# A change to a kernel

A Trainium2 kernel in raw Bass. Each change is traced through the code before it is run; then its result is given, and at the end why.

## The inputs

From the reference program:

~~~python
D_MODEL = 1024
BATCH = 1
SEQ = 256
DEPTH = 2
HEAD_DIM = 64
NSA_HEADS = 4
DIFF_HEADS = 4
FOX_HEADS = 8
NSA_WIDTH = NSA_HEADS * HEAD_DIM
DIFF_WIDTH = DIFF_HEADS * HEAD_DIM
FOX_WIDTH = FOX_HEADS * HEAD_DIM
MIX_WIDTH = NSA_WIDTH + DIFF_WIDTH + FOX_WIDTH
NSA_KV_HEADS = 1
NSA_GROUP = NSA_HEADS // NSA_KV_HEADS
NSA_BRANCHES = 3
CMP_BLOCK = 32
CMP_STRIDE = 16
CMP_HIDDEN = 256
SLC_BLOCK = 64
SLC_TOPK = 16
WINDOW = 512
DIFF_QK_DIM = HEAD_DIM // 2
DIFF_V_DIM = HEAD_DIM
D_FF = 2752
PLE_DIM = 256
ROPE_THETA = 10000.0
QUERY_BLOCK = 128
SLC_QUERY_BLOCK = 32
LN_EPS = 1e-5
NEG_BIG = -1e30
DEEPNORM_ALPHA = (2.0 * DEPTH) ** 0.25
DEEPNORM_BETA = (8.0 * DEPTH) ** -0.25
IN_SPLITS = (
    NSA_WIDTH,
    6 * NSA_KV_HEADS * HEAD_DIM,
    NSA_BRANCHES * NSA_HEADS,
    2 * DIFF_HEADS * DIFF_QK_DIM,
    2 * DIFF_HEADS * DIFF_QK_DIM,
    DIFF_HEADS * DIFF_V_DIM,
    FOX_WIDTH, FOX_WIDTH, FOX_WIDTH,
    FOX_HEADS,
)
IN_COLS = sum(IN_SPLITS)
N_MOD = 9
def setup_inputs(seed=0):
    out = dict(first_inputs(seed))
    for name, value in second_inputs(seed + 1).items():
        if name != "x":
            out[name + "_2"] = value
    return out
def setup_inputs(seed=0):
    import zlib
    import numpy as np
    out = dict(_drawn_inputs(seed))
    spreads = {}
    factors = {'fox_b_f': 51.448,
     'nsa_pos_k': 200.0,
     'nsa_pos_v': 200.0,
     'nsa_phi_k1': 28.798,
     'nsa_phi_k2': 28.361,
     'diff_lambda': 5.678,
     'diff_subln_g': 176.418,
     'ple_b_gate': 22.853,
     'conv_pw1_b_2': 8.0,
     'conv_dw_b_2': 6.09,
     'conv_ln_g_2': 3.005,
     'conv_ln_b_2': 8.0,
     'conv_pw2_b_2': 5.129,
     'attn_sink_2': 8.0,
     'nsa_phi_v1': 3.256,
     'nsa_phi_v2': 2.95}
    for name, (base, spread) in spreads.items():
        noise = np.random.default_rng([zlib.crc32(name.encode()), seed]).standard_normal(out[name].shape)
        drawn = base * np.exp(spread * noise) if base else spread * noise
        out[name] = __import__('jax').numpy.asarray(drawn.astype(out[name].dtype))
    for name, factor in factors.items():
        out[name] = (out[name] * factor).astype(out[name].dtype)
    return out
~~~

## The kernel

This version passes the check below. Parts that the changes do not touch are left out, as marked.

~~~python
import math
from contextlib import ExitStack
import numpy as np
import concourse.bass as bass
from concourse import mybir
P = 128
D = 1024
KT = D // P
S = 256
ST = S // P
DEPTH = 2
FF = 2816
# ... lines 13 to 21 left out
CMP_BLOCK, CMP_STRIDE = 32, 16
NC = (S - CMP_BLOCK) // CMP_STRIDE + 1
HID = 256
# ... lines 25 to 31 stand in the diff
F32 = mybir.dt.float32
F32R = mybir.dt.float32r
ALU = mybir.AluOpType
# ... lines 35 to 37 left out
PROJ_SCALE = [1.0, 1.0, 64 ** -0.5, 32 ** -0.5, 1.0, 64 ** -0.5, 64 ** -0.5, 1.0, 1.0]
V_SLC, V_WIN, V_DIFF, V_FOX, V_ALL = 0, 64, 128, 384, 896
def columns():
# ... lines 41 to 47 stand in the diff
                   (f"fox_b{l}", 1), (f"lam{l}", 4 * 32), (f"subln{l}", 64),
                   (f"ada_b{l}", NMOD * KT), (f"norm_g{l}", 3 * KT)]
    at, place = 0, {}
# ... lines 51 to 54 left out
def lay_constants(inp):
    place, width = columns()
    c = np.zeros((P, width), np.float32)
    def put(name, a, rows=slice(0, P)):
        s, w = place[name]
        c[rows, s:s + w] = a
# ... lines 61 to 71 left out
    def rope_tables(name, dim, pos):
# ... lines 73 to 76 left out
        put(f"{name}_sin", np.sin(ang) * sign)
# ... lines 78 to 81 left out
    inv = (np.float32(10000.0) ** (-np.arange(16, dtype=np.float32) / np.float32(16))).astype(np.float32)
    t = np.arange(S)
    where = np.where((p % 64 < 32)[:, None], (t // 64)[None, :], (t % 64)[None, :]).astype(np.float32)
    ang = where * inv[p % 16][:, None]
    put("ax_cos", np.cos(ang))
    put("ax_sin", np.sin(ang) * np.where(p % 32 < 16, -1.0, 1.0)[:, None])
    seen = (ends[None, None, :] <= np.arange(S).reshape(ST, P).T[:, :, None])
    put("cmp_add", np.where(seen, 0.0, NEG).reshape(P, ST * NC))
# ... lines 90 to 96 stand in the diff
    put("final_g", cols(inp["final_g_2"]))
    put("sink", np.broadcast_to(inp["attn_sink_2"].reshape(1, 16), (P, 16)))
    put("conv_w", inp["conv_dw_w_2"][0].reshape(TAPS, KT, P).transpose(2, 1, 0).reshape(P, KT * TAPS))
    put("conv_b", cols(inp["conv_dw_b_2"][0]))
    put("conv_ln_g", cols(inp["conv_ln_g_2"][0]))
    put("conv_ln_b", cols(inp["conv_ln_b_2"][0]))
    put("pw1_b", cols(inp["conv_pw1_b_2"][0]))
    put("pw2_b", cols(inp["conv_pw2_b_2"][0]))
    for l in range(DEPTH):
        put(f"ln_g{l}", cols(inp["ln_g"][l]))
        put(f"ln_b{l}", cols(inp["ln_b"][l]))
        put(f"ple_b{l}", cols(inp["ple_b_gate"][l]))
        put(f"pos{l}", inp["nsa_pos_k"][l].T, slice(0, 64))
# ... lines 110 to 118 left out
def stream():
# ... lines 120 to 244 left out
        elif kind in ("down", "rows"):
# ... lines 246 to 278 left out
class Seen:
    def __init__(self):
        self.at = {}
    def __call__(self, sem, n=1):
        self.at[sem.name] = self.at.get(sem.name, 0) + n
        return self.at[sem.name]
    def now(self, sem):
        return self.at.get(sem.name, 0)
def build(nc, weights, consts, norms, x_in, tokens_in, ctx_in, out, n_quarters):
# ... lines 288 to 290 left out
    with ExitStack() as stack:
        def sb(name, shape, dt=F32):
            return stack.enter_context(nc.sbuf_tensor(name, shape, dt))
        def sem(name):
            return stack.enter_context(nc.semaphore(name))
        ps = stack.enter_context(nc.psum_tensor("ps", [P, 8, 512], F32))
# ... lines 297 to 307 left out
        std = sb("std", [P, 512])
# ... lines 309 to 311 left out
        mod_a = sb("mod_a", [P, 3, KT, 2])
# ... lines 313 to 336 left out
        rms = sb("rms", [P, 8])
        moments = sb("moments", [P, ST, 2, 6])
# ... lines 339 to 345 stand in the diff
            return flat[:, start:start + n].rearrange(f"p ({names}) -> p {names}", **dict(zip("abcd", shape)))
        def carve(start, *shape):
# ... lines 348 to 352 left out
        heads = carve(8960, ST, D)
# ... lines 354 to 360 left out
        square = hidden
        wide = hidden[:, KT:2 * KT, :]
        conv_in = carve(0, KT, 2, S + 2 * PAD)
        conv_out = carve(KT * 2 * (S + 2 * PAD), KT, 512)
# ... lines 365 to 369 left out
        def c(name, rows=slice(0, P)):
            s, w = place[name]
            return cst[rows, s:s + w]
# ... lines 373 to 397 left out
        stat_ready = sem("stat_ready")
        y_ready = sem("y_ready")
# ... lines 400 to 405 stand in the diff
        in_ready = sem("in_ready")
        sig_ready = sem("sig_ready")
# ... lines 408 to 499 left out
        def fills_before(l, n):
            return GROUPS * l + 6 * n + (4 if (n, l) != (2, 1) else 6)
        def has_fill(n, l):
            return (n, l) != (2, 1)
# ... lines 504 to 512 left out
            at = S + k % 2 * P
            return x[:, 4 * t + k // 2, at:at + P]
        def turned_x(k):
# ... lines 516 to 521 stand in the diff
            return [(k, h, cols) for k in range(KT) for h, cols in enumerate(halves(T))]
        ROPED = (T_KSLC, T_NQ, T_DQ, T_DK)
        FOXES = (T_FQ, T_FQ + 2, T_FK, T_FK + 2)
# ... lines 525 to 589 left out
        class PE:
# ... lines 591 to 609 left out
            def mm(self, out, lhsT, rhs, first, last, **kw):
                return nc.tensor.matmul(out, lhsT, rhs, start=first, stop=last, **kw)
# ... lines 612 to 701 left out
            def rows_product(self, n, lhs, ready):
                def product(t, a, f, w, first, last):
                    rows = slice(t * P, t * P + P)
# ... lines 705 to 713 left out
                ready(n - 2)
                ready(n - 1)
# ... lines 716 to 723 left out
                            m.then_inc(y_ready, 1)
            def stat(self, T, bank, ready, src, k):
                self.pe.wait_ge(ready, self.seen(ready))
# ... lines 727 to 741 stand in the diff
                if self.turns:
                    self.pe.wait_ge(cols_taken, self.turns)
                self.turns += 1
                self.pe.wait_ge(rows_taken, self.turns)
                for i in range(4):
                    m = self.mm(ps[:, bank, 2 * i:2 * i + 2], row_buf[:, i * P:i * P + P], c("row_sel"), True, True)
# ... lines 748 to 753 stand in the diff
                    w = self.raw_quarter()
                    strip = slice(32 * (k % 4), 32 * (k % 4) + 32)
                    self.done(self.mm(ps[strip, rows, :], cs[:, k, :], w, k < 4, k >= 4))
                self.fills += 1
            def stream(self, n, bank=5):
                self.pe.wait_ge(masks_ready, 3)
                for _ in range(n):
                    self.mm(ps[:, bank, :], r(ident_r[:]), r(low_r[:].unsqueeze(1).broadcast_to([P, 4, P])), True, True, skip_group_check=True)
            def fills_out(self):
                if self.fills:
                    self.pe.wait_ge(rows_taken, self.fills)
                if self.turns:
                    self.pe.wait_ge(cols_taken, self.turns)
            def post_norm(self, scale, eps, g, b):
# ... lines 768 to 771 left out
                self.fill(2, 3)
# ... lines 773 to 780 left out
                    m = turn(1, k)
                    if k % 2 == 1:
                        m.then_inc(x_turned, 1)
# ... lines 784 to 796 stand in the diff
                self.group([(ps[:, d, 0:S], True) for d in range(4)], S, coming=coming)
                w = [self.raw_quarter() for _ in range(4)]
                p = self.raw_quarter()
                for k in range(2):
                    for a in range(2):
                        for i in range(4):
                            d = 4 * a + i
                            m = self.mm(y_tile(S, d), w[2 * k + a][:, i * P:i * P + P], p[:, k * S:k * S + S], k == 0 and d % 2 == 0, k == 1,
                                        skip_group_check=True)
                        m.then_inc(quarter_done, 2 if k and a else 1)
                for d in range(4, KT):
                    self.pe.wait_ge(sig_ready, self.seen.now(sig_ready) + d - 3)
# ... lines 809 to 813 left out
            def mixer(self, l):
# ... lines 815 to 834 left out
                def swap(t, name, bank):
                    self.mm(ps[:, bank, :], c(name), proj[:, t:t + 2, :], True, True).then_inc(swapped, 1)
                def phi(part):
                    for n in range(4 * part, 4 * part + 4):
                        w = self.raw_quarter()
                        for i in range(2):
                            at = 32 * (2 * (n % 2) + i)
                            m = self.mm(ps[at:at + 32, 6, 0:HID], block_kv[:, 2 * n + i, :], w[:, i * HID:i * HID + HID], n < 2, n >= CMP_BLOCK // 2 - 2,
                                        skip_group_check=True)
# ... lines 844 to 867 left out
                self.mm(ps[0:32, 6, HID:2 * HID], c("sel32"), phi_s, True, True).then_inc(phi_summed, 1)
# ... lines 869 to 923 left out
                def scores(first):
# ... lines 925 to 931 left out
                    for m in range(2):
                        for n, (a, b) in enumerate(((high_at, high_at), (low_at, high_at), (high_at, low_at))):
                            for j in pair:
                                qt, kt, p0, wd, _, _ = JOBS[j][1][m]
                                rows = slice(p0, p0 + wd)
                                self.mm(ps[:, score_bank(j), m * S:m * S + kw], r(a(qt)[rows, 0, own]), r(b(kt)[rows, 0, 0:kw]),
                                        m == 0 and n == 0, False, skip_group_check=True)
                    for j in pair:
                        for m in range(2):
                            p0, wd, _, fh = JOBS[j][1][m][2:]
                            rows = slice(p0, p0 + wd)
                            if fh is not None:
                                self.mm(ps[:, score_bank(j), m * S:m * S + kw], r(pick_r[rows, fh:fh + 1].broadcast_to([64, P])), r(forget_r[rows, 0:kw]),
                                        False, False, skip_group_check=True)
                    for j in pair:
                        both = ps[:, score_bank(j), :].rearrange("p (m k) -> p m k", m=2)[:, :, t * P:kw]
                        self.mm(both, r(ident_r[:]), r(low_r[:].unsqueeze(1).broadcast_to([P, 2, P])), False, True,
                                skip_group_check=True).then_inc(score_ready, 1)
# ... lines 950 to 953 left out
                pe.wait_ge(out_taken, seen.now(out_taken))
# ... lines 955 to 1010 left out
            def conv(self):
                pe, seen = self.pe, self.seen
                coming = self.coming_input(512)
                for n in range(KT):
                    if n >= 2:
                        pe.wait_ge(conv_taken, seen.now(conv_taken) + n - 1)
                    for a in range(2):
                        self.group([(ps[:, 2 * (n % 2) + g, :], True) for g in range(2)], 512, coming=coming if n == 0 else None, halves=(a,))
                        self.fill(6, 7)
                seen(conv_taken, KT)
                self.fill(6, 7)
                self.fill(6, 7)
# ... lines 1023 to 1030 stand in the diff
                for d in range(2, KT):
                    self.tile(y_tile(512, d), 512)
                    self.follow(512, d)
            def attention(self):
                pe, seen = self.pe, self.seen
                i0 = seen.now(in_ready)
                seen(in_ready, 2 * KT)
                self.group([(ps[:, 0, 0:S], True), (ps[:, 0, S:512], False)], S, coming=[i0 + 2 * k + 1 for k in range(KT)])
                pe.wait_ge(in_ready, seen.now(in_ready))
# ... lines 1040 to 1043 left out
                for a in range(4):
                    h, lo = self.quarter()
                    for t in range(4):
                        for i in range(2):
                            k = 2 * a + i
                            m = self.mm3(ps[:, 6 + t // 2, 256 * (t % 2):256 * (t % 2) + 256], self.z(k, slice(t * P, t * P + P)),
                                         (h[:, i * 256:i * 256 + 256], lo[:, i * 256:i * 256 + 256]), k == 0 and t % 2 == 0, k == KT - 1,
                                         skip_group_check=True)
                    self.done(m)
                pe.wait_ge(proj_ready, seen(proj_ready, 6))
                for n in range(4):
                    self.mm(ps[:, n, :], c("swapax"), q_at[:, 2 * n:2 * n + 2, :], True, True).then_inc(swapped, 1)
                self.mm(ps[:, 4, :], c("swapax"), k_at[:, :, 0:S], True, True).then_inc(swapped, 1)
# ... lines 1057 to 1062 left out
                def scores(first):
                    pair = (first, first + 1)
                    for n, (a, b) in enumerate(((zh, zh), (zl, zh), (zh, zl))):
                        for j in pair:
                            t, p, g, i = JOBS2[j]
                            rows = slice(64 * i, 64 * i + 64)
                            at = S * (4 * p + g) + t * P
                            self.mm(ps[:, score_bank(j), :], r(flat(a)[rows, at:at + P]), r(flat(b)[rows, 2048 + 512 * p:2048 + 512 * p + 512]),
                                    n == 0, False, skip_group_check=True)
                    for j in pair:
                        t = JOBS2[j][0]
                        self.mm(ps[:, score_bank(j), P:2 * P] if t == 0 else ps[:, score_bank(j), 0:P], r(ident_r[:]), r((low_r if t == 0 else high_r)[:]),
                                False, True, skip_group_check=True).then_inc(score_ready, 1)
# ... lines 1076 to 1079 left out
                self.fill(7, 4)
                self.turn_heads()
                self.fills_out()
# ... lines 1083 to 1089 stand in the diff
        class Act:
            def __init__(self, act):
                self.act, self.seen = act, Seen()
# ... lines 1093 to 1098 left out
            def f(self, out, in_, func, **kw):
                return nc.scalar.activation(out, in_, func, **kw)
# ... lines 1101 to 1120 left out
            def split_x(self, T):
# ... lines 1122 to 1132 left out
                if not self.q:
# ... lines 1134 to 1137 left out
                    for dst, src in ((ident_r, "ident"), (low_r, "low"), (high_r, "high")):
                        self.f(r(dst[:]), c(src), ACT.Copy).then_inc(masks_ready, 1)
                    self.f(cs[:, :, 0:2], c("csil").rearrange("p (k c) -> p k c", k=KT), ACT.Silu).then_inc(cs_ready, 1)
# ... lines 1141 to 1175 left out
            def fill(self, rows=4, cols=6):
                self.take_rows()
                self.q += KT
                self.rows_at, self.rows_bank = self.q, rows
# ... lines 1180 to 1185 stand in the diff
                    self.f(r(zh[:, k, cols]), self.src[:, k, cols], func, bias=bias(k, h)).then_inc(norm_ready, 1)
                    if n in splits:
                        self.ahead(splits.index(n) - 4)
                self.seen(in_ready, len(pieces(T)))
            def post_norm(self, scale, eps, g, b):
                act, seen = self.act, self.seen
                self.root_first()
                self.fill(2, 3)
                for t in range(ST):
                    act.wait_ge(moments_ready, seen(moments_ready))
                    self.f(root[:, t:t + 1], mean_var[:, t, 1:2], ACT.Sqrt, bias=c("eps")[:, eps:eps + 1]).then_inc(std_ready, 1)
                    act.wait_ge(unit_ready, seen(unit_ready))
                    own = tokens(t) if t == 0 else tokens(t, 2, 2)
                    self.f(own, own, ACT.Identity, bias=unit[:, t, 1:2], scale=unit[:, t, 0:1]).then_inc(normed_by_act, 1)
# ... lines 1200 to 1209 left out
            def pre_norm(self, T, n, l):
# ... lines 1211 to 1214 left out
                for k in range(KT):
# ... lines 1216 to 1219 left out
                    self.f(square[:, k, 0:T], x[:, k, 0:T], ACT.Square).then_inc(sq_ready, 1)
# ... lines 1221 to 1223 left out
                if has_fill(n, l):
                    self.fill(6, 7)
                elif self.taken < fills_before(l, n):
# ... lines 1227 to 1233 stand in the diff
                act.wait_ge(mods_ready, 9 * l + 3 * n + 1)
                self.src = wide
                self.scaled(T, ACT.Identity, lambda k, h: mods[:, 3 * n, k, h:h + 1], (1, 4, 7, 10) if T == 512 else (0, 2, 4, 6))
                self.ahead()
            def ple(self, l):
                self.ahead()
                self.take_rows()
                for d in range(KT):
# ... lines 1242 to 1248 left out
                    self.f(square[:, d, 0:S], ps[:, d % 4, d // 4 * S:d // 4 * S + S], ACT.Sigmoid,
                           bias=c(f"ple_b{l}")[:, d:d + 1]).then_inc(sig_ready, 1)
                if l == DEPTH - 1:
                    self.fill()
            def mixer(self, l):
# ... lines 1254 to 1261 left out
                def foxes(n, bank):
                    self.used(4)
                    self.f(r(high_at(FOXES[n], 2)), ps[:, bank, :].rearrange("p (a s) -> p a s", a=2), ACT.Copy, scale=PROJ_SCALE[5 + n]).then_inc(qk_high, 1)
                for n in range(5):
# ... lines 1266 to 1270 left out
                    else:
                        self.f(proj[:, 2 * n:2 * n + 2, :], ps[:, n % 4, :], ACT.Copy, scale=PROJ_SCALE[n]).then_inc(proj_ready, 1)
                    if n == 2:
# ... lines 1274 to 1276 left out
                        self.f(fl[:, 1, :], fl[:, 0, :], ACT.Exp, scale=-1.0).then_inc(act_step, 1)
                        act.wait_ge(act_step, seen(act_step))
                        self.f(fl[:, 1, :], fl[:, 1, :], ACT.Ln, bias=c("eps", slice(0, 8))[:, 3:4]).then_inc(forget_act, 1)
# ... lines 1280 to 1316 left out
                def exps(j, b):
                    t, maps, _, _ = JOBS[j]
                    for m in range(2):
                        self.f(probs[:, b, m * S:m * S + (t + 1) * P], ps[:, score_bank(j), m * S:m * S + (t + 1) * P], ACT.Exp,
                               bias=neg_max[:, j, m:m + 1], accum_out=sums[:, j, m:m + 1]).then_inc(exp_done, 1)
                self.jobs(len(JOBS), exps)
                act.wait_ge(rms_in, seen(rms_in))
                self.f(rms[:], rms[:], ACT.Sqrt, bias=c("eps")[:, 1:2], scale=1.0 / 64).then_inc(rms_act, 1)
# ... lines 1325 to 1356 left out
            def gate_of(self, n):
                self.act.wait_ge(quarter_done, self.q + RING)
                if n >= 2:
                    self.act.wait_ge(conv_taken, self.seen.now(conv_taken) + n - 1)
                self.f(gated[:, n % 2, :], ps[:, 2 * (n % 2) + 1, :], ACT.Sigmoid,
                       bias=c("pw1_b")[:, KT + n:KT + n + 1]).then_inc(sig_ready, 1)
            def conv(self):
# ... lines 1364 to 1377 left out
                for n in range(1, KT):
                    act.wait_ge(conv_taken, seen.now(conv_taken) + n + 1)
                    for t in range(SIDES[n]):
# ... lines 1381 to 1383 left out
                        self.f(side[:, at % 4, :].rearrange("p (a s) -> p a s", a=2), conv_in[:, n, :, t:t + S], ACT.Copy,
                               scale=w[:, n, t:t + 1]).then_inc(side_product, 1)
# ... lines 1386 to 1398 left out
                    if n < KT - 1:
                        self.q += 2
                        self.gate_of(n + 1)
                        self.fill(6, 7)
# ... lines 1403 to 1407 left out
                self.ahead()
                for k in range(0, KT, 2):
# ... lines 1410 to 1416 stand in the diff
                    act.wait_ge(act_step, seen(act_step))
                    self.f(r(zh[:, k, :]), conv_out[:, k, :], ACT.Copy).then_inc(norm_ready, 1)
                seen(in_ready, KT)
                self.by_tile = True
            def attention(self):
                act, seen = self.act, self.seen
                for n in range(5):
                    self.used(4)
                    if n < 4:
                        self.f(q_at[:, 2 * n:2 * n + 2, :], ps[:, n, :], ACT.Copy, scale=64 ** -0.5).then_inc(proj_ready, 1)
# ... lines 1427 to 1444 left out
                def exps(j, b):
                    self.f(probs[:, b, :], ps[:, score_bank(j), :], ACT.Exp, bias=neg_max[:, j, 0:1], accum_out=sums[:, j, 0:1]).then_inc(exp_done, 1)
                    t, p, g, i = JOBS2[j]
                    h = 4 * (2 * p + i) + g
                    self.f(sink_e[:, j:j + 1], c("sink")[:, h:h + 1], ACT.Exp, bias=neg_max[:, j, 0:1]).then_inc(sink_ready, 1)
                self.fill(7, 4)
# ... lines 1451 to 1454 left out
            def finish(self):
                act, seen = self.act, self.seen
                self.root_first()
                for k in range(KT):
# ... lines 1459 to 1465 stand in the diff
        class Dve:
            def __init__(self, dve):
# ... lines 1468 to 1484 left out
            def link(self, ins):
                self.steps += 1
                ins.then_inc(dve_step, 1)
                self.dve.wait_ge(dve_step, self.steps)
# ... lines 1489 to 1505 left out
            def stt(self, out, a, s, b, op0, op1):
                return nc.vector.scalar_tensor_tensor(out, a, s, b, op0, op1)
# ... lines 1508 to 1513 left out
            def lows(self, T, src):
                for k, h, cols in pieces(T):
                    self.dve.wait_ge(norm_ready, self.seen(norm_ready))
                    self.tt(r(zl[:, k, cols]), src[:, k, cols], zh[:, k, cols], ALU.subtract).then_inc(in_ready, 1)
            def ffn(self, T, rms=False):
# ... lines 1519 to 1523 left out
                with v.Fori(0, LOOPS) as i:
                    for j in range(STEPS):
# ... lines 1526 to 1531 left out
                        self.tt(h[:, i, j, 0:T], gated[:, j % 2, 0:T], up, ALU.mult).then_inc(hidden_ready, 1)
# ... lines 1533 to 1556 left out
            def take_cols(self, bank):
# ... lines 1558 to 1562 left out
                nc.vector.tensor_copy(mods_raw[:].rearrange("p a k c -> p (a k c)")[:, 8 * g:8 * g + 8], ps[:, bank, 0:8]).then_inc(cols_taken, 1)
# ... lines 1564 to 1566 left out
            def fill(self, rows=4, cols=6):
                self.take_cols(cols)
                self.q += KT
                self.fills += 1
# ... lines 1571 to 1591 left out
            def post_norm(self, scale, eps, g, b):
# ... lines 1593 to 1598 left out
                def moments_of(t, a):
# ... lines 1600 to 1605 left out
                    self.stt(z, z, scale, y, ALU.mult, ALU.add).then_inc(z_ready, 1)
# ... lines 1607 to 1610 left out
                def unit_of(t):
                    v.wait_ge(moments_ready, seen(moments_ready))
                    v.wait_ge(std_ready, seen(std_ready))
                    self.link(nc.vector.reciprocal(unit[:, t, 0:1], root[:, t:t + 1]))
                    self.stt(unit[:, t, 1:2], mean_var[:, t, 0:1], -1.0, unit[:, t, 0:1], ALU.mult, ALU.mult).then_inc(unit_ready, 1)
# ... lines 1616 to 1622 left out
                self.ts(own, own, mean_var[:, 1, 0:1], unit[:, 1, 0:1], ALU.subtract, ALU.mult).then_inc(normed_by_dve, 1)
                for m in range(KT + 1):
                    if m < KT:
                        if m % 2 == 0:
                            v.wait_ge(x_turned, seen(x_turned))
                        self.ts(x[:, m, 0:S], turned_x(m), g[:, m:m + 1], b[:, m:m + 1], ALU.mult, ALU.add).then_inc(shifted, 1)
                    if m >= 1:
# ... lines 1630 to 1634 left out
                            self.ahead(2 * k - 6)
                        if k == 2 and pending:
                            self.take_cols(3)
# ... lines 1638 to 1643 stand in the diff
                    v.wait_ge(ctx_landed, 16)
# ... lines 1645 to 1664 stand in the diff
                        self.stt(r(zl[:, k, cols]), wide[:, k, cols], mods[:, 3 * n, k, h:h + 1], zh[:, k, cols], ALU.add, ALU.subtract).then_inc(in_ready, 1)
                        if k == 0 and h == per - 1:
                            self.ahead(-4)
                        if k in (1, 3, 5, 7) and h == per - 1:
                            self.ahead(k // 2 - 4)
                if has_fill(n, l) and not early:
                    self.take_cols(7)
                self.ahead()
            def ple(self, l):
# ... lines 1674 to 1676 left out
                for n in range(4):
# ... lines 1678 to 1683 left out
                    self.tt(x[:, 2 * n:2 * n + 2, 0:S], x[:, 2 * n:2 * n + 2, 0:S], square[:, 2 * n:2 * n + 2, 0:S], ALU.add).then_inc(res_ready, 1)
# ... lines 1685 to 1696 left out
            def mixer(self, l):
# ... lines 1698 to 1709 left out
                def foxes(n, bank):
                    v.wait_ge(qk_high, hi0 + 5 + n)
                    self.stt(r(low_at(FOXES[n], 2)), ps[:, bank, :].rearrange("p (a s) -> p a s", a=2), PROJ_SCALE[5 + n], high_at(FOXES[n], 2),
                             ALU.mult, ALU.subtract).then_inc(qk_low, 1)
                def values(n, bank):
                    nc.vector.tensor_copy(val[:, :, 256 * n:256 * n + 256], ps[:, bank, :].rearrange("p (r m) -> p r m", r=2)).then_inc(val_ready, 1)
# ... lines 1716 to 1718 left out
                for half in range(2):
                    rows = slice(64 * half, 64 * half + 64)
# ... lines 1721 to 1723 left out
                    self.tt(block_kv[rows, :, NC * half:NC * half + NC], window, pos, ALU.add).then_inc(blocks_ready, 1)
# ... lines 1725 to 1771 left out
                for i in range(2):
                    src = ps[:, 4 + i, 0:64].rearrange("p (t s c) -> p t s c", t=ST, s=2)[:, :, :, 0:NC]
# ... lines 1774 to 1807 left out
                def take(j, b):
# ... lines 1809 to 1817 left out
                    src = ps[:, 5 + b, 0:2 * P].rearrange("p (m d) -> p m d", m=2)[:, :, 0:64]
# ... lines 1819 to 1822 left out
                    else:
                        half = tmp[:, 0, 0:P].rearrange("p (m d) -> p m d", m=2)
# ... lines 1825 to 1849 left out
            def turn_heads(self):
                v, seen = self.dve, self.seen
                for t in range(ST):
                    for b in range(2):
                        v.wait_ge(heads_ready, seen(heads_ready))
                        rows = slice(t * P, t * P + P)
                        self.tt(r(zl[:, 4 * b:4 * b + 4, rows]), ps[:, 2 * t + b, :].rearrange("p (k q) -> p k q", k=4),
                                zh[:, 4 * b:4 * b + 4, rows], ALU.subtract).then_inc(in_ready, 1)
# ... lines 1858 to 1874 left out
            def residual(self, T, g):
# ... lines 1876 to 1878 left out
                for k, h, cols in pieces(T):
                    if h == 0 and (T == 512 or k % 2 == 0):
                        self.y_wait(T, k if T == 512 else k + 1)
                    self.stt(x[:, k, cols], y_tile(T, k)[:, cols], mods[:, g, k, h:h + 1], x[:, k, cols], ALU.mult, ALU.add).then_inc(res_ready, 1)
                v.wait_ge(res_ready, seen(res_ready, KT * T // S))
            def conv(self):
# ... lines 1885 to 1890 left out
                def gate(n):
                    v.wait_ge(sig_ready, seen(sig_ready))
                    self.stt(conv_in[:, n, :, PAD:PAD + S], ps[:, 2 * (n % 2), :].rearrange("p (a s) -> p a s", a=2), c("pw1_b")[:, n:n + 1],
                             gated[:, n % 2, :].rearrange("p (a s) -> p a s", a=2), ALU.add, ALU.mult).then_inc(conv_taken, 1)
# ... lines 1895 to 1909 left out
                for n in range(KT):
                    acc = ps[:, 4 + n % 2, :].rearrange("p (a s) -> p a s", a=2)
                    part = conv_out[:, n, :].rearrange("p (a s) -> p a s", a=2)
# ... lines 1913 to 1918 left out
                    for t in range(first, TAPS):
# ... lines 1920 to 1932 left out
                        if n >= KT - 2 and t == TAPS - 4 or n == 0 and t in (3, PAD - 1, 17, 24, TAPS - 1) or 0 < n < KT - 2 and t in (first + 6, TAPS - 4):
# ... lines 1934 to 1937 left out
                v.wait_ge(stat_ready, seen(stat_ready))
                for k in range(0, KT, 2):
                    self.tt(conv_out[:, k:k + 2, :], conv_out[:, k:k + 2, :], ps[:, 0, :].unsqueeze(1).broadcast_to([P, 2, 512]), ALU.subtract).then_inc(dev_ready, 1)
# ... lines 1941 to 1951 stand in the diff
                        self.tt(r(zl[:, k, :]), conv_out[:, k, :], zh[:, k, :], ALU.subtract).then_inc(in_ready, 1)
                self.link(self.tt(cmp_s[:], c("pw2_b"), mods[:, 5, :, 0], ALU.mult))
                self.link(self.tt(cmp_m[:], c("pw2_b"), mods[:, 5, :, 1], ALU.mult))
                for k, h, cols in pieces(512):
                    i = self.ts(x[:, k, cols], x[:, k, cols], (cmp_s, cmp_m)[h][:, k:k + 1], None, ALU.add)
                self.link(i)
# ... lines 1958 to 1964 left out
            def attention(self):
# ... lines 1966 to 1973 left out
                for n in range(6):
                    v.wait_ge(qk_high, seen(qk_high))
                    at = slice(512 * n, 512 * n + 512)
                    src = q_at[:, 2 * n:2 * n + 2, :].rearrange("p a b -> p (a b)") if n < 4 else k_at[:, n - 4, :]
                    self.tt(r(flat(zl)[:, at]), src, flat(zh)[:, at], ALU.subtract).then_inc(qk_low, 1)
# ... lines 1979 to 1981 left out
                def maxima(j, b):
# ... lines 1983 to 1985 left out
                    self.ts(neg_max[:, j, 0:1], coef[:, j, 0:1], c("sink")[:, h:h + 1], -1.0, ALU.max, ALU.mult).then_inc(max_ready, 1)
                def copy(j, b):
                    nc.vector.tensor_copy(probs_t[:, b, :], ps[:, 3 + b, :]).then_inc(probs_t_ready, 1)
                def take(j, b):
# ... lines 1990 to 1992 left out
                    self.link(self.tt(sums[:, j, 0:1], sums[:, j, 0:1], sink_e[:, j:j + 1], ALU.add))
                    self.link(nc.vector.reciprocal(coef[:, j, 1:2], sums[:, j, 0:1]))
                    v.wait_ge(out_ready, seen(out_ready))
                    self.ts(heads[:, t, 64 * h:64 * h + 64], ps[:, 5 + b, 0:64], coef[:, j, 1:2], None, ALU.mult).then_inc(out_taken, 1)
                self.jobs(len(JOBS2), maxima, copy, take)
                self.ts(rms[:, 0:1], coef[:, 0, 0:1], 1.0, None, ALU.mult).then_inc(heads_whole, 1)
                self.fill(7, 4)
                self.turn_heads()
# ... lines 2001 to 2010 stand in the diff
            stages(Dve(dve))
        @block.gpsimd
        def _(pool):
            pool.dma_start(x[:, :, S:512], tokens_in).then_inc(tokens_landed, 16)
            first = 0
            for kind, key, _, n, _ in stream():
# ... lines 2017 to 2024 left out
            for m in range(2 * DEPTH):
# ... lines 2026 to 2028 left out
                for t in range(ST):
                    nc.gpsimd.tensor_tensor(tokens(t), tokens(t), norm_gb[:, 0], ALU.mult).then_inc(pool_step, 1)
# ... lines 2031 to 2041 left out
            for n in range(1, KT):
                part = conv_out[:, n, :]
                for t in range(SIDES[n]):
# ... lines 2045 to 2048 left out
                    if t == 0:
                        nc.gpsimd.tensor_scalar(part, side[:, at % 4, :], c("conv_b")[:, n:n + 1], None, ALU.add).then_inc(side_added, 1)
                    else:
                        nc.gpsimd.tensor_tensor(part, part, side[:, at % 4, :], ALU.add).then_inc(side_added, 1)
# ... lines 2053 to 2058 left out
            pool.dma_start(out, wide[:, :, 0:S]).then_inc(stored, 16)
# ... lines 2060 to 2081 left out
~~~

## The check

Each version is built for the chip and then run in the instruction-level simulator with its race detector on. The run must end, and the outputs must be finite and agree with the reference within bounds. A version can fail by a data race, a semaphore race, a deadlock, NaN or inf, wrong values, a read of memory that it has not written, or a refusal by the build. The simulator fills memory that was never written with NaN and refuses most reads of bytes that still belong to an earlier tile.

## Change 1, to the kernel above

~~~diff
--- before.py
+++ after.py
@@ -25,7 +25,6 @@
 TAPS = 31
 SIDES = (0, 7, 9, 9, 9, 9, 9, 13)
 LATE_FILLS = 3
-WARM = 18
 PAD = (TAPS - 1) // 2
 NMOD = 9
 PITCH = 32
@@ -41,7 +40,7 @@
     widths = [("ident", P), ("swap64", P), ("swap32", P), ("swapax", P), ("mean", P), ("row_sel", 2), ("low", P), ("high", P),
               ("nsa_cos", S), ("nsa_sin", S), ("diff_cos", S), ("diff_sin", S), ("ax_cos", S), ("ax_sin", S),
               ("cmp_add", ST * NC), ("cmp_mul", ST * NC), ("kc_cos", NC), ("kc_sin", NC),
-              ("eps", 4), ("pick", 8), ("sel32", 32), ("csil", KT * 2), ("final_g", KT), ("sink", 16), ("conv_w", KT * TAPS),
+              ("eps", 6), ("pick", 8), ("sel32", 32), ("csil", KT * 2), ("final_g", KT), ("sink", 16), ("conv_w", KT * TAPS),
               ("conv_b", KT), ("conv_ln_g", KT), ("conv_ln_b", KT), ("pw1_b", 2 * KT), ("pw2_b", KT)]
     for l in range(DEPTH):
         widths += [(f"ln_g{l}", 3 * KT), (f"ln_b{l}", 3 * KT), (f"ple_b{l}", KT), (f"pos{l}", CMP_BLOCK),
@@ -90,7 +89,7 @@
     put("cmp_mul", np.where(seen, 1.0, 0.0).reshape(P, ST * NC))
     put("pick", (p[:, None] % 32 == np.arange(8)[None, :]).astype(np.float32))
     put("sel32", (p[:, None] % 32 == np.arange(32)[None, :]).astype(np.float32))
-    put("eps", np.array([4e-5, 1e-5, 1e-6, 1.0], np.float32))
+    put("eps", np.array([4e-5, 1e-5, 1e-6, 1.0, 1e-6 / D, 0.0], np.float32))
     def cols(a):
         return a.reshape(-1, P).T
     put("csil", np.stack([cols(inp["c_2"]), cols(inp["c_ctx_2"])], -1).reshape(P, KT * 2))
@@ -339,7 +338,6 @@
         mean_var = sb("mean_var", [P, ST, 2])
         root = sb("root", [P, ST])
         unit = sb("unit", [P, ST, 2])
-        rstd = std
         def carve_of(flat, start, *shape):
             n = int(np.prod(shape))
             names = " ".join("abcd"[:len(shape)])
@@ -400,6 +398,8 @@
         dev_ready = sem("dev_ready")
         sq_ready = sem("sq_ready")
         std_ready = sem("std_ready")
+        recip_ready = sem("recip_ready")
+        rstd_ready = sem("rstd_ready")
         scaled_ready = sem("scaled_ready")
         norm_ready = sem("norm_ready")
         shifted = sem("shifted")
@@ -516,6 +516,8 @@
             return ps[:, 4 + k // 2, k % 2 * S:k % 2 * S + S]
         def y_bank(b):
             return ps[:, 4 + b, :].rearrange("p (t s) -> p t s", t=2)
+        def in_halves(a):
+            return a.rearrange("p (h s) -> p h s", h=2)
         def halves(T):
             return [slice(i, i + S) for i in range(0, T, S)]
         def pieces(T):
@@ -727,15 +729,29 @@
                 m = self.mm(ps[:, bank, 0:T], c("mean"), src[:, k, 0:T], k == 0, k == KT - 1, skip_group_check=True)
                 if k == KT - 1:
                     m.then_inc(stat_ready, 1)
+            def power(self, T, bank, k):
+                n = T // 4
+                for j in range(4):
+                    m = self.mm(ps[32 * j:32 * j + 32, bank, 0:n], c("mean")[:, 0:32], square[:, k, j * n:j * n + n], k == 0, k == KT - 1,
+                                skip_group_check=True)
+                if k == KT - 1:
+                    m.then_inc(stat_ready, 1)
+            def power_of(self, T, k):
+                self.pe.wait_ge(sq_ready, self.seen(sq_ready))
+                self.power(T, 0, k)
+            def spread(self, T, bank):
+                n = T // 4
+                self.pe.wait_ge(recip_ready, self.seen(recip_ready))
+                for part in range(2):
+                    for half in range(2):
+                        rows = slice(32 * (2 * half + part), 32 * (2 * half + part) + 32)
+                        self.mm(ps[:, bank + half, part * n:part * n + n], c("mean", rows), std[rows, 0:n], True, True).then_inc(rstd_ready, 1)
+                    if part == 0:
+                        self.pe.wait_ge(rstd_ready, self.seen.now(rstd_ready) + 2)
+                self.seen(rstd_ready, 4)
             def follow(self, T, d):
                 if d >= 2:
-                    self.stat(T, 0, sq_ready, square, d - 2)
-            def stats(self, T, bank, ready, per, src):
-                for k in range(KT):
-                    if k % 2 == 0:
-                        self.pe.wait_ge(ready, self.seen(ready, per))
-                    m = self.mm(ps[:, bank, 0:T], c("mean"), src[:, k, 0:T], k == 0, k == KT - 1)
-                m.then_inc(stat_ready, 1)
+                    self.power_of(T, d - 2)
             def turn_rows(self, bank):
                 if self.turns == self.fills:
                     return
@@ -748,6 +764,8 @@
                 m.then_inc(rows_turned, 1)
             def fill(self, rows=4, cols=6):
                 self.turn_rows(cols)
+                self.fill_rows(rows)
+            def fill_rows(self, rows):
                 if self.fills == 0:
                     self.pe.wait_ge(cs_ready, 1)
                 for k in range(KT):
@@ -784,13 +802,17 @@
                 self.stream(4, 0)
             def pre_norm(self, T, n, l):
                 for k in range(KT) if (n, l) == (0, 0) else (6, 7):
-                    self.stat(T, 0, sq_ready, square, k)
+                    self.power_of(T, k)
                 if has_fill(n, l):
-                    self.fill(6, 7)
-                if self.turns < fills_before(l, n):
+                    self.turn_rows(7)
+                elif self.turns < fills_before(l, n):
                     self.turn_rows(3)
                 assert self.turns >= fills_before(l, n)
-                self.stream(WARM + (8 if T == 512 else 0))
+                self.stream(2)
+                self.spread(T, 4)
+                if has_fill(n, l):
+                    self.fill_rows(6)
+                self.stream(4 if has_fill(n, l) else 12)
             def ple(self, l):
                 coming = self.coming_input(S)
                 self.fills_out()
@@ -1023,8 +1045,13 @@
                 for k in range(KT):
                     self.stat(512, 0, z_ready, conv_out, k)
                 self.stream(12, 2)
-                self.stats(512, 1, sq_ready, 1, square)
-                self.stream(20, 2)
+                for k in range(KT):
+                    if k % 2 == 0:
+                        pe.wait_ge(sq_ready, seen(sq_ready))
+                    self.power(512, 1, k)
+                self.stream(6, 2)
+                self.spread(512, 4)
+                self.stream(14, 2)
                 coming = self.coming_input(S)
                 self.fills_out()
                 self.group([(y_tile(512, d), True) for d in range(2)], 512, coming=coming)
@@ -1083,7 +1110,8 @@
                 self.square_product(S)
             def finish(self):
                 for k in (6, 7):
-                    self.stat(S, 0, sq_ready, square, k)
+                    self.power_of(S, k)
+                self.spread(S, 4)
         @block.tensor
         def _(pe):
             stages(PE(pe))
@@ -1180,6 +1208,8 @@
                 self.fills += 1
             def root_first(self):
                 self.f(spare[:], c("eps")[:, 0:1], ACT.Sqrt)
+            def roots_of(self, T, bank):
+                self.f(std[:, 0:T // 4], ps[:, bank, 0:T // 4], ACT.Sqrt, bias=c("eps")[:, 4:5], scale=1.0 / D).then_inc(std_ready, 1)
             def scaled(self, T, func, bias, splits):
                 for n, (k, h, cols) in enumerate(pieces(T)):
                     self.act.wait_ge(scaled_ready, self.seen(scaled_ready))
@@ -1227,7 +1257,7 @@
                     self.take_rows()
                 self.ahead(-7 if T == 512 else -5)
                 act.wait_ge(stat_ready, seen(stat_ready))
-                self.f(std[:, 0:T], ps[:, 0, 0:T], ACT.Sqrt, bias=c("eps")[:, 2:3]).then_inc(std_ready, 1)
+                self.roots_of(T, 0)
                 self.ahead(-5)
                 self.take_rows()
                 self.ahead(-4)
@@ -1410,7 +1440,7 @@
                     act.wait_ge(dev_ready, seen(dev_ready))
                     self.f(square[:, k:k + 2, :], conv_out[:, k:k + 2, :], ACT.Square).then_inc(sq_ready, 1)
                 act.wait_ge(stat_ready, seen(stat_ready, 2))
-                self.f(std[:], ps[:, 1, :], ACT.Sqrt, bias=c("eps")[:, 2:3]).then_inc(std_ready, 1)
+                self.roots_of(512, 1)
                 for k in range(KT):
                     act.wait_ge(scaled_ready, seen(scaled_ready))
                     self.f(conv_out[:, k, :], conv_out[:, k, :], ACT.Silu, bias=c("conv_ln_b")[:, k:k + 1]).then_inc(act_step, 1)
@@ -1459,7 +1489,7 @@
                     act.wait_ge(res_ready, seen(res_ready))
                     self.f(square[:, k, 0:S], x[:, k, 0:S], ACT.Square).then_inc(sq_ready, 1)
                 act.wait_ge(stat_ready, seen(stat_ready))
-                self.f(std[:, 0:S], ps[:, 0, 0:S], ACT.Sqrt, bias=c("eps")[:, 2:3]).then_inc(std_ready, 1)
+                self.roots_of(S, 0)
         @block.scalar
         def _(act):
             stages(Act(act))
@@ -1638,6 +1668,9 @@
                         if k in (3, 5, 7):
                             self.ahead(k // 2 - 4)
                 self.ahead()
+            def recip_of(self, T):
+                self.dve.wait_ge(std_ready, self.seen(std_ready))
+                nc.vector.reciprocal(std[:, 0:T // 4], std[:, 0:T // 4]).then_inc(recip_ready, 1)
             def pre_norm(self, T, n, l):
                 v, seen = self.dve, self.seen
                 if (n, l) == (0, 0):
@@ -1645,20 +1678,24 @@
                 early = self.taken < fills_before(l, n)
                 if has_fill(n, l):
                     self.filled()
+                self.recip_of(T)
                 if early:
                     self.take_cols(7 if has_fill(n, l) else 3)
                 assert self.taken >= fills_before(l, n)
                 self.ahead(-7 if T == 512 else -5)
                 v.wait_ge(mods_ready, 9 * l + 3 * n + 2)
-                v.wait_ge(std_ready, seen(std_ready))
+                v.wait_ge(rstd_ready, seen(rstd_ready, 4))
                 seen(stat_ready)
-                self.link(nc.vector.reciprocal(rstd[:, 0:T], std[:, 0:T]))
+                rstd = ps[:, 4:6, 0:T // 2]
                 items = pieces(T)
                 per = T // S
                 for m in range(len(items) + 1):
                     if m < len(items):
                         k, h, cols = items[m]
-                        self.stt(wide[:, k, cols], x[:, k, cols], mod_a[:, n, k, h:h + 1], rstd[:, cols], ALU.mult, ALU.mult).then_inc(scaled_ready, 1)
+                        if T == 512:
+                            self.stt(wide[:, k, cols], x[:, k, cols], mod_a[:, n, k, h:h + 1], rstd[:, h], ALU.mult, ALU.mult).then_inc(scaled_ready, 1)
+                        else:
+                            self.stt(in_halves(wide[:, k, cols]), in_halves(x[:, k, cols]), mod_a[:, n, k, h:h + 1], rstd, ALU.mult, ALU.mult).then_inc(scaled_ready, 1)
                     if m >= 1:
                         k, h, cols = items[m - 1]
                         v.wait_ge(norm_ready, seen(norm_ready))
@@ -1941,11 +1978,12 @@
                 self.ahead()
                 v.wait_ge(dev_ready, seen(dev_ready, 4))
                 seen(stat_ready)
-                v.wait_ge(std_ready, seen(std_ready))
-                self.link(nc.vector.reciprocal(rstd[:], std[:]))
+                self.recip_of(512)
+                v.wait_ge(rstd_ready, seen(rstd_ready, 4))
+                rstd = ps[:, 4:6, 0:S]
                 for m in range(KT + 1):
                     if m < KT:
-                        self.stt(conv_out[:, m, :], conv_out[:, m, :], c("conv_ln_g")[:, m:m + 1], rstd[:], ALU.mult, ALU.mult).then_inc(scaled_ready, 1)
+                        self.stt(in_halves(conv_out[:, m, :]), in_halves(conv_out[:, m, :]), c("conv_ln_g")[:, m:m + 1], rstd, ALU.mult, ALU.mult).then_inc(scaled_ready, 1)
                     if m >= 1:
                         k = m - 1
                         v.wait_ge(norm_ready, seen(norm_ready))
@@ -2001,10 +2039,10 @@
                 self.last_product()
             def finish(self):
                 v, seen = self.dve, self.seen
-                v.wait_ge(std_ready, seen(std_ready))
-                self.link(nc.vector.reciprocal(rstd[:, 0:S], std[:, 0:S]))
+                self.recip_of(S)
+                v.wait_ge(rstd_ready, seen(rstd_ready, 4))
                 for k in range(KT):
-                    i = self.stt(wide[:, k, 0:S], x[:, k, 0:S], c("final_g")[:, k:k + 1], rstd[:, 0:S], ALU.mult, ALU.mult)
+                    i = self.stt(in_halves(wide[:, k, 0:S]), in_halves(x[:, k, 0:S]), c("final_g")[:, k:k + 1], ps[:, 4:6, 0:S // 2], ALU.mult, ALU.mult)
                 i.then_inc(result_ready, 1)
         @block.vector
         def _(dve):
~~~

### Trace

1. Hunks in order.
   - `WARM` removed. Constant "eps" widens from 4 to 6 columns, adding 1e-6/D and 0.0.
   - The alias `rstd = std` goes. Semaphores `recip_ready` and `rstd_ready` are added, and so is the view `in_halves`.
   - PE: new `power` (four 32-partition strips of one bank), `power_of` and `spread` (banks `bank` and `bank+1`). `stats` removed. `follow` now uses `power_of`. `fill` is split into `turn_rows` and `fill_rows`.
   - PE `pre_norm`: turn, `stream(2)`, `spread(T, 4)`, `fill_rows(6)`, then `stream(4)` or `stream(12)`.
   - PE `conv`: `power` into bank 1, `stream(6, 2)`, `spread(512, 4)`, `stream(14, 2)`. PE `finish`: `spread(S, 4)`.
   - ACT: `roots_of` writes `std[:, 0:T // 4]` in `pre_norm`, `conv` and `finish`.
   - DVE: `recip_of` works in place on `std`. The scaling reads rstd from `ps[:, 4:6, ...]` in `pre_norm`, `conv` and `finish`.

2. Constants. "eps" has width 6 and the put array has 6 entries. The printed older uses take columns 0 to 3, whose values are unchanged; `roots_of` takes column 4. `D` is 1024. This closes.

3. Is the new arithmetic the same as before? The old code took Sqrt of bank 0 with eps 1e-6, so "mean" must hold 1/D.
   - `power` puts the mean square v on every row of strip j, for tokens j*n to j*n+n.
   - `roots_of` gives sqrt(v/D + 1e-6/D), that is std/32. The reciprocal is 32/std.
   - `spread` contracts 32 rows of 1/1024 against it: 32 * 32/1024 = 1, so 1/std comes out on all 128 partitions.
   - The values are as intended.

4. Are the token positions right?
   - With T=512, n=128. Strip 0 goes to bank 4 columns 0:128 and strip 1 to bank 4 columns 128:256. Strips 2 and 3 go to bank 5. Then `ps[:, 4:6, 0:256][:, h]` is half h, matching `cols`.
   - With T=256, n=64. The banks hold tokens 0:128 and 128:256, and `in_halves` splits x the same way.
   - This closes.

5. Do the strips of `power` disturb each other? Each output is one 32-partition quadrant of one bank, and `first` is k == 0. The Trainium skill's PSUM page makes the zero region the bank times the quadrants written, so four open groups in four quadrants are independent. All 128 rows are written before ACT reads them. This closes.

6. Do row tiles collide inside `spread`? The same page says different row tiles may not access one bank at once. Part 0 uses rows 0:32 into bank 4 and rows 64:96 into bank 5. PE then waits `self.seen.now(rstd_ready) + 2`, which only those two matmuls can meet. Part 1 uses rows 32:64 into bank 4 and rows 96:128 into bank 5. The wait closes it, and the later `self.seen(rstd_ready, 4)` keeps the count.

7. Is there a cycle in the handshake?
   - ACT raises `std_ready` after `stat_ready`. DVE waits it in `recip_of` and raises `recip_ready`. PE waits that and raises `rstd_ready` by 4. DVE waits 4 more.
   - `fill_rows(6)` now comes after the spread. ACT calls `roots_of` before the second `take_rows`, so ACT is not held ahead of the root in the printed lines.
   - DVE calls `recip_of` before `take_cols`; the turn of bank 7 is issued before the spread in any case.
   - DVE `filled()` is left out. No printed line closes a cycle.

8. Who else touches banks 4 and 5 while rstd sits there? In `conv`, both warm-up calls pass bank 2, and DVE's accumulators in banks 4 and 5 are read before it reaches `recip_of` in program order. The next group has its `coming` input waits on `in_ready`, although that function is left out. In `finish` nothing follows the spread on PE. Those two places close on the printed lines.

9. Does the same hold for `pre_norm`? The calls there are `self.stream(2)`, `self.spread(T, 4)`, optionally `self.fill_rows(6)`, and `self.stream(4 if has_fill(n, l) else 12)`. No bank is passed. The definition, which no hunk changes, is `def stream(self, n, bank=5)`, with body `self.mm(ps[:, bank, :], r(ident_r[:]), r(low_r[:]...), True, True, ...)`. So the last stream writes all 512 columns of bank 5 on all 128 partitions with the mask "low". `spread(T, 4)` at half = 1 has just put the second half of rstd in that bank.

10. Does anything hold that stream until DVE has read rstd? `stream` waits only `masks_ready` at 3, met long before. `fill_rows` waits `cs_ready` once and its weight quarters, and writes bank 6; none of its printed waits concerns DVE's scaling. The PE has no wait on `scaled_ready`, `norm_ready` or `in_ready` between the spread and the stream.

11. First trip, (n, l) = (0, 0). PE's part 1 matmul into bank 5 finishes and raises `rstd_ready` to 4. DVE leaves its wait and starts `self.stt(wide[...], x[...], mod_a[...], rstd...)`. If T is 512, items with h = 1 read bank 5, up to the sixteenth item; if T is 256, every item reads both banks, up to the eighth. Each item is interleaved with a `norm_ready` wait. Meanwhile PE issues the fill into bank 6 and then four matmuls into bank 5. In the middle trips the picture is the same. At (2, 1) there is no fill, so twelve mask matmuls follow the spread directly.

12. The old code could stream into bank 5 here because rstd lived in the SBUF buffer `std`. Now the PE write and the DVE reads of bank 5 have no ordering. The Trainium skill calls a TensorE write with a VectorE read on the same bank and quadrant a collision, and the mask would also replace rstd. The first `stream(2)` is harmless, since `spread` overwrites its columns later on the same engine.

13. Remaining operands. Each new DVE `stt` takes x or conv_out from SBUF and one PSUM tensor, within the one-PSUM-input limit. The matmul operands start at partitions 0/32/64/96. The printed calls of `stats` and uses of `WARM` are all replaced. Nothing here fails earlier.

14. Weighing. The unordered pair on bank 5 arises in every `pre_norm`, from the first, whatever the timing. Wrong values would follow only if the run went on; a race detector meets the unordered write and read first. The forecast is a data race, on PSUM bank 5.

Verdict before the run: it fails with a data race (chance of passing: 4 in 100).

### Result

The version failed with a data race.

~~~text
PsumBankConflict: PSUM bank conflict (core 0): DVE READ(ps) and the earlier PE WRITE(ps) both use PSUM bank 5, partitions 0-31, and nothing orders them: the earlier instruction is PE instruction #8250 and engine DVE is only synchronized with PE instructions through #8238.
Prior Instruction I-10056 :  PE Matmult out=[dt.float32@ps_set+2560:[[4096, 128], [1, 512]]] in=[dt.float32r@low_r_set:[[128, 128], [0, 4], [1, 128]], dt.float32r@ident_r_set:[[128, 128], [1, 128]]] start_tensor_calc=True stop_tensor_calc=True tile_size=(128, 128) tile_position=(0, 0) 
Current Instruction I-27471 : DVE TensorScalarPtr out=[dt.float32@hidden_set+4352:[[11264, 128], [1, 256]]] in=[dt.float32@x_set+256:[[4096, 128], [1, 256]], dt.float32@mod_a_set+1:[[48, 128], [1, 1]], dt.float32@ps_set+2560:[[4096, 128], [1, 256]]] op0=AluOpType.mult reverse0=False op1=AluOpType.mult reverse1=False apply_transpose=False is_tensor_scalar_addr=False is_scalar_tensor_tensor=True is_tensor_tensor_scan=False negate_second_output=False  update:S[scaled_ready]++1
~~~

## Trying a fix

Steps 9 to 12 found it. PE #8250 writes `ps_set+2560`, bank 5, with `low_r`; DVE, synchronized only through PE #8238, reads rstd's second half there. The eight `fill_rows(6)` products and four stream products make the twelve between. The trailing stream needs a bank outside 4 and 5.

~~~diff
--- before.py
+++ after.py
@@ -813,5 +813,5 @@
                 if has_fill(n, l):
                     self.fill_rows(6)
-                self.stream(4 if has_fill(n, l) else 12)
+                self.stream(4 if has_fill(n, l) else 12, 0)
             def ple(self, l):
                 coming = self.coming_input(S)
~~~

Bank 0 held the power sums. ACT's root reads them before `std_ready`, DVE waits that before `recip_ready`, and PE waits that in `spread`, so the stream into bank 0 is ordered. Later PE groups there follow in queue order. Banks 4 and 5 keep rstd. The conv streams already pass bank 2. The main risk is left out of print: `y_tile` after the spread in `conv`, or another default stream, may still meet bank 4 or 5. No count changes. Chance of passing: 80 in 100.

The patched version passed the check.

The run confirms that moving the trailing stream to bank 0 removes the conflict, and that no `y_tile` or default stream meets rstd in a way that the check refuses. The patched version was not run on a chip. The patch cures the fault and adds no wait, so nothing of the change is given up. The twelve are #8239 to #8250, the reported write included; their split into eight and four assumes that PE #8238 ends `spread`, which is likely but not printed.

## Why change 1 failed

Queue order on PE protects nothing that another engine still reads: a TensorE write to a PSUM bank and quadrant must be ordered against every read of it by another engine, and must come after the last read of any bytes that it replaces; otherwise it has to go elsewhere. Before the change rstd lay in SBUF, in `std`, so the default bank was free. The fault could spoil a run on a chip: the Trainium skill's PSUM page says that a TensorE write meeting a VectorE read in one bank and quadrant raises an error and spoils the read.

The trace in hindsight. The forecast was right. Steps 9 and 10 decided it. One detail in step 7 is false: "the turn of bank 7 is issued before the spread in any case". At (2, 1) there is no such turn; the code has a conditional `self.turn_rows(3)`. The order before `spread` still holds. Step 8 also miscounts: it says "both warm-up calls" in `conv`, where three are printed, `stream(12, 2)`, `stream(6, 2)` and `stream(14, 2)`; all pass bank 2, so the streams are still harmless. Its claim that `conv` closes "on the printed lines" is false: `y_tile` and `coming_input` are left out, and DVE raises the first `in_ready` before its last reads of rstd, so a wait for that first tile would not order the group after them. Step 12 says that `spread` overwrites the columns of `stream(2)`; it overwrites only the first T // 2 of the 512, which are those that rstd uses, so the stream is still harmless to rstd. The quarter waits in step 10 rest on the left-out `raw_quarter`, and step 7 leaves `filled()` unread. The message shows one unordered pair, at n = 0 and T = 512; that the conflict arises in "every `pre_norm`, from the first" was not run. That the patched version passed settles, for the simulator, the handshake and arithmetic of steps 3 to 7.

To carry over. When a value moves from SBUF into a PSUM bank, check every matmul issued while it is live, including dummy warm-up matmuls whose bank comes from a default argument. For each that writes a bank and quadrant of the value, find the wait that orders it against every read by another engine, after the last read if it would overwrite the value, or give it another bank.
